# A change to a kernel

A Trainium2 kernel in raw Bass. Each change is traced through the code before it is run; then its result is given, and at the end why.

## The inputs

From the reference program:

~~~python
D_MODEL = 1024
BATCH = 1
SEQ = 1024
DEPTH = 1
DEC_BATCH = 8
DEC_SEQ = 4
PAST_LEN = 2048
PAGE_SIZE = 128
D_MIX = D_MODEL
D_A = D_MIX // 2
D_B = D_MIX - D_A
H_A = 4
DV_A = D_A // H_A
DK_A = DV_A // 2
H_B = 4
DH_B = D_B // H_B
CONV_W = 4
CHUNK = 64
Q_BLOCK = 128
PLE_DIM = 256
EPS = 1e-6
D_IN = 4 * D_A + 3 * D_B
SPLITS = [D_A, 2 * D_A, 3 * D_A, 4 * D_A, 4 * D_A + D_B, 4 * D_A + 2 * D_B]
kernel_name = "hymba_diffattn_mlstm_step"
~~~

The reference program's inputs, by name, type and shape:

~~~text
x_prompt: float32 [1, 1024, 1024]
x_sample: float32 [8, 4, 1024]
cache_k: float32 [1, 160, 128, 4, 128]
cache_v: float32 [1, 160, 128, 4, 128]
state_conv: float32 [1, 8, 3, 512]
state_C: float32 [1, 8, 4, 128, 128]
state_n: float32 [1, 8, 4, 128]
state_m: float32 [1, 8, 4]
page_table: int32 [8, 16]
p_prompt: float32 [1, 1, 1024, 256]
p_sample: float32 [1, 8, 4, 256]
norm_pre_g: float32 [1, 1024]
norm_post_g: float32 [1, 1024]
w_in: float32 [1, 1024, 3584]
lam_q1: float32 [1, 64]
lam_k1: float32 [1, 64]
lam_q2: float32 [1, 64]
lam_k2: float32 [1, 64]
attn_norm_g: float32 [1, 512]
conv_w: float32 [1, 4, 512]
conv_b: float32 [1, 512]
w_q_b: float32 [1, 4, 128, 128]
w_k_b: float32 [1, 4, 128, 128]
w_v_b: float32 [1, 4, 128, 128]
w_if: float32 [1, 1536, 8]
b_if: float32 [1, 8]
mlstm_norm_g: float32 [1, 512]
mlstm_skip: float32 [1, 512]
w_out: float32 [1, 1024, 1024]
ple_w: float32 [1, 256, 1024]
ple_gate_w: float32 [1, 1024, 1024]
ple_norm_g: float32 [1, 1024]
~~~

## The kernel

This version passes the check below. Parts that the changes do not touch are left out, as marked.

~~~python
import concourse.bass as bass
from concourse import mybir
from contextlib import ExitStack
F32 = mybir.dt.float32
F32R = mybir.dt.float32r
I32 = mybir.dt.int32
BF16 = mybir.dt.bfloat16
ALU = mybir.AluOpType
ACT = mybir.ActivationFunctionType
AX = mybir.AxisListType
P = 128
D = 1024
H = 4
DH = 128
SEQ = 1024
NSEQ, STEPS = 8, 4
SMP = NSEQ * STEPS
# ... lines 18 to 20 left out
CH = SEQ // P
# ... lines 22 to 25 left out
GP = 2
GROUPS = PAGES // GP
# ... lines 28 to 35 left out
QA, KA, VA, ZA, XB, OB, ZB = (4 * n for n in range(7))
# ... lines 37 to 39 left out
ORDER = [first + n for first in (XB, OB, ZB, QA, KA, VA, ZA) for n in range(4)]
PIECES = 4 * NT
EVENTS = 3 * NT
WEIGHTS = 2 * NT
WEIGHTS_DONE = [2 * w + 2 if w < NT else NT + w + 1 for w in range(WEIGHTS)]
XT = [(t * P, P) for t in range(CH)] + [(SEQ, SMP)]
HEAD = [0, 1, 2, 3, 8, 4, 5, 6, 7]
def bc(ap, n):
    return ap.rearrange("p (h o) -> p h o", o=1).broadcast_to([ap.shape[0], ap.shape[1], n])
def lead(ap, n):
    return ap.rearrange("p (o t) -> p o t", o=1).broadcast_to([ap.shape[0], n, ap.shape[1]])
FILLS = [(1, 0, 2, 1, 1, 1, 1)] + 3 * [(1, 1, 2, 1, 1, 1, 1)] + [(1, 0, 3, 3, 2, 2, 2), (1, 1, 3, 1, 1, 1, 2),
                                                               (1, 1, 3, 1, 1, 1, 2), (1, 1, 3, 1, 1, 2, 2)]
CONV_SAMPLE = 4 * H
CONV_FIRST = CONV_SAMPLE + 4 * H
# ... lines 55 to 62 stand in the diff
EXP_STEP = (IN_BATCH + 1, KEY_STEPS + 1)
COEF_STEP = (IN_BATCH + 6, KEY_STEPS + 8)
VALUE_STEP = [(IN_BATCH + 5, KEY_STEPS + 7)[m // IN_BATCH] + m % IN_BATCH for m in range(KEY_STEPS)]
AO_STEP = tuple(VALUE_STEP[IN_BATCH * (b + 1) - 1] + 1 for b in range(BATCHES))
NEW = PAGES // 4
TURNS = [(0, NEW), (0, 0), (0, 1), (0, 2), (0, 3), (1, 0), (1, NEW), (1, 1), (1, 2), (1, 3)]
TURN_STEP = {(b, t): (IN_BATCH + 4, KEY_STEPS + 5)[b] + (8 * t if t < NEW else b) for b, t in TURNS}
MERGE_STEP = AO_STEP[1] + 1
STEPS_OF_DECODE = MERGE_STEP + 3
VALUES_AT = {n: m for m, n in enumerate(VALUE_STEP)}
# ... lines 73 to 89 stand in the diff
def scored(m):
    return m + 1 + m // IN_BATCH
def stored(b, g):
    return (GROUPS + 1) * b + g + 1
def turned(b, t):
    return TURNS.index((b, t)) + 1
def program(nc, io):
    ctx = ExitStack()
    with ctx:
        def sb(name, shape, dt=F32):
            return ctx.enter_context(nc.sbuf_tensor(name, shape, dt))
        def sem(name):
            return ctx.enter_context(nc.semaphore(name))
        ps = ctx.enter_context(nc.psum_tensor("ps", [P, 8, 512], F32))
# ... lines 104 to 131 left out
        def tok(tile, t0, n, rows=slice(0, P)):
            if t0 >= SEQ:
                return U0[rows, tile, HALF + t0 - SEQ:HALF + t0 - SEQ + n]
            return U0[rows, tile, t0:t0 + n] if t0 < HALF else U1[rows, tile, t0 - HALF:t0 - HALF + n]
# ... lines 136 to 153 left out
        hhi.append(place("hhi1", [P, KC, HALF], F32R))
        hlo.append(place("hlo1", [P, KC, HALF], F32R))
# ... lines 156 to 158 left out
        assert top[0] <= nc.sbuf_usable_end, top[0]
        def h_cols(t):
            return (0, HALF) if t == CH else (t // H, t % H * P)
        def chunk_buffers(hf, first):
# ... lines 163 to 166 left out
            shapes.append(shapes.pop(3))
# ... lines 168 to 175 left out
        half_buffers.append(chunk_buffers(1, base))
        end_of_chunks = base + 33856
        assert top[0] <= end_of_chunks
# ... lines 179 to 183 left out
        Cs = place("Cs", [P, NSEQ * H, DH + 1])
        xpad = place("xpad", [P, H, NSEQ, 7])
        nrow = place("nrow", [SMP, DH])
        AblkS = place("AblkS", [P, H, SMP])
        DgS = place("DgS", [P, H, NSEQ])
        decS = place("decS", [P, H, NSEQ])
        g5 = place("g5", [H, 8, NSEQ, 5])
        gs = place("gs", [H, 6, SMP])
        boS = place("boS", [P, P])
        assert top[0] <= u1_end, (top[0], u1_end)
        top[0] = u0_base + ZA * FIRST * 4
        qmask = place("qmask", [P, NSEQ, H, SMP])
        kwm = place("kwm", [SMP, 2, H, DH])
        nout = place("nout", [SMP, DH])
        assert top[0] <= u0_base + XB * FIRST * 4
        crow = place("crow", [24, 512], offset=u0_base + ZA * FIRST * 4 + NSEQ * H * SMP * 4)
        top[0] = u0_base + ZA * FIRST * 4
# ... lines 201 to 213 left out
        mask_w = place("mask_w", [P, PART])
# ... lines 215 to 219 left out
        assert top[0] <= end_of_chunks, top[0]
        xbP = place("xbP", [3, 512], offset=base + 2 * CH * P * 4)
        kS = place("kS", [SMP, 512], offset=base + 2 * CH * P * 4 + 3 * PART * 4)
        xbS = place("xbS", [SMP, 512], offset=base + 2 * CH * P * 4 + 4 * PART * 4)
        top[0] = end_of_chunks
        ptab = place("ptab", [1, NSEQ * PAGES], I32)
        assert top[0] <= base + 2 * KC * FIRST * 4
        weights_in = top[0]
        Kr = place("Kr", [P, GROUPS, 512])
        S[0] = place("S0", [P, PAST + SMP])
        kTs = place("kTs", [P, 2, H, GP * PAGE])
        assert top[0] <= base + 2 * KC * (FIRST + HALF) * 4, top[0]
# ... lines 232 to 234 left out
        q8 = place("q8", [P, NSEQ, H, 32])
        assert top[0] <= nc.sbuf_usable_end, top[0]
# ... lines 237 to 239 left out
        assert top[0] <= u0_base + ZB * FIRST * 4
# ... lines 241 to 244 left out
        assert base + KC * D * 4 <= weights_in and weights_in + KC * D * 4 <= rest_of_tail
# ... lines 246 to 252 left out
        assert top[0] <= nc.sbuf_usable_end, top[0]
# ... lines 254 to 257 left out
                return r0[:, tile, HALF + t0 - SEQ:HALF + t0 - SEQ + n]
            return r0[:, tile, t0:t0 + n] if t0 < HALF else r1[:, tile, t0 - HALF:t0 - HALF + n]
        rows = [place(f"rows{n}", [P, D], offset=u0_base + VA * FIRST * 4 + n * D * 4) for n in range(2)]
        rows.append(place("rows2", [P, D], offset=u1_base + VA * HALF * 4))
        gpost = place("gpost", [P, D], offset=u1_base + VA * HALF * 4 + D * 4)
        half_k = KC // 2
        wgate = [place("wgate0", [P, half_k, D], offset=u0_base + XB * FIRST * 4),
                 place("wgate1", [P, half_k, D], offset=u1_base + XB * HALF * 4)]
        wgate_lo = [place("wgate_lo0", [P, half_k, D], F32R, offset=u0_base + XB * FIRST * 4),
                    place("wgate_lo1", [P, half_k, D], F32R, offset=u1_base + XB * HALF * 4)]
        wout_lo = place("wout_lo", [P, KC, D], F32R, offset=weights_in)
        wout_k = [wout[:, k, :] for k in range(KC)]
        wout_lo_k = [wout_lo[:, k, :] for k in range(KC)]
        wgate_k = [wgate[k // half_k][:, k % half_k, :] for k in range(KC)]
        wgate_lo_k = [wgate_lo[k // half_k][:, k % half_k, :] for k in range(KC)]
# ... lines 273 to 279 stand in the diff
            nd_ready cu_ready C_done obT_ready h_gated sq_ready hrs_ready hn_ready hTr_ready
            bo_t bo_done xsk_ready kt_ready vt_ready kt_stored vt_stored out_v_prompt score_pair
            row_min pexp w_done wT_ready wT_stored pv_ready psq prs on_ready onT_ready a_done wgate_in
            y_ready y_x prow_T prow_stored pw_ready x1T_ready gate_ready gate_sig t_done out_ready
            params_in out_sample out_state mean_ready w_step soft_step hist_in row_sq row_rs
            row_step plew_in gpost_in den_sq w_hi w_lo cat_hi cat_lo x1T_hi x1T_lo""".split()
        s = {n: sem(n) for n in names}
        once = {"pe": """vecT_ready hist_ready nT_ready weights_T folded s_q_proj s_k_proj s_v_proj s_gates s_kvtok s_sqk s_GT
            s_AB s_inter s_intra s_obT s_nrow s_hT state_ready krow_ready vrow_ready xbrow_ready last3_ready as_T_ready as_T2""",
                "act": """lam_exp vec_ready hist_stored n_stored qkT_stored wqk_stored s_q_stored s_k_stored s_vaug
            s_E s_nd_scaled s_sq s_nout state_stored krow_stored vrow_stored xbrow_stored last3_stored as_norm as_n2""",
                "dve": """lam_ready wvT_stored wg_stored xpad_new s_kw s_arg s_W s_nd s_hn s_bo as_done""",
                "pool": """ident_ready s_rs mask_w_zero mask_w_ready as_hrs"""}
        signal, done = {}, {}
        for engine, steps in once.items():
            steps_done = sem(f"{engine}_once")
            for n, name in enumerate(steps.split()):
# ... lines 297 to 310 left out
        def two(u):
            return 0 <= u < UNITS and PARTS[u] == 2
        def part_of(un, c):
            first = c * PART
            return first, min(PART, (tile_of(un) + 1) * P - first)
        block = ctx.enter_context(nc.Block())
        @block.sync
        def _(sp):
# ... lines 319 to 334 left out
            def load_heads(hf):
                for j, name in enumerate(("w_k_b", "w_v_b")):
# ... lines 337 to 341 left out
            for n, name in enumerate(("conv_b", "attn_norm_g", "mlstm_norm_g", "mlstm_skip")):
                sp.dma_start(vrow[16 + 4 * n:20 + 4 * n, :], io[name][0].rearrange("(c p) -> c p", p=P)
                             ).then_inc(s["params_in"], 16)
            for n, name in enumerate(("lam_q1", "lam_k1", "lam_q2", "lam_k2")):
# ... lines 346 to 365 left out
            sp.wait_ge(s["s_C"], NSEQ)
            put("out_sample", io["C_sample"][0].rearrange("b h d e -> d (b h) e"), Cs[:, :, 0:DH])
            put("out_sample", io["m_sample"][0].rearrange("b h -> h b"), g5[:, 4, :, STEPS],
                allow_slow_non_contiguous=True)
            sp.wait_ge(*done["s_nout"])
            put("out_sample", io["n_sample"][0].rearrange("b h d -> (b h) d"), nout[:, :])
# ... lines 372 to 378 left out
            for b in range(BATCHES):
                sp.dma_start(ptab[0:1, 64 * b:64 * b + 64].rearrange("o (g j k) -> o g j k", g=GROUPS, k=GP),
                             io["page_table"][PACK * b:PACK * b + PACK, :].rearrange("(o j) (g k) -> o g j k", o=1, k=GP)
# ... lines 382 to 389 left out
            def key_pages(n):
                if n % 4 == 0:
                    page[:] = nc.values_load_multi_w_load_instructions(
                        ptab[0:1, n * GP:n * GP + GROUPS], engines=[mybir.EngineType.SP], min_val=0, max_val=POOL - 1)[1]
                if n >= 4:
                    sp.wait_ge(s["k_used"], n - 3)
                for k in range(GP):
                    sp.dma_start(Kr[:, GP * (n % 4) + k, :],
                                 ck[bass.ds(page[GP * (n % 4) + k], 1), :, :].rearrange("o p d -> (o p) d")
# ... lines 399 to 402 left out
            for pos in range(POSITIONS):
                if pos < CH:
                    sp.wait_ge(s["kt_stored"], pos + 1)
                    sp.dma_start(kp[pos * P:(pos + 1) * P, :], ktok[:, pos, :]).then_inc(k_out[pos // H], 16)
                    sp.wait_ge(s["vt_stored"], pos + 1)
                    put("out_v_prompt", vp[pos * P:(pos + 1) * P, :], vtok[:, pos, :])
                for n in range(DECODED[pos - 1] if pos else 0, DECODED[pos]):
                    if n + 4 < KEY_STEPS:
                        key_pages(n + 4)
                if pos == CH - 1:
# ... lines 413 to 418 left out
                    put("out_sample", io["k_sample"][0].rearrange("b t h d -> (b t) (h d)"), kS[:, :])
                    sp.wait_ge(*done["vrow_stored"])
                    put("out_sample", io["v_sample"][0].rearrange("b t h d -> (b t) (h d)"), vS[:, :])
                    sp.wait_ge(*done["xbrow_stored"])
                    for b in range(NSEQ):
                        put("out_sample", io["conv_sample"][0, b], xbS[STEPS * b + 1:STEPS * b + STEPS, :])
                    sp.wait_ge(*done["last3_stored"])
                    put("out_sample", io["conv_prompt"][0, 0], xbP[:, :])
                    sp.wait_ge(s["vt_ready"], CH)
                    put("gpost_in", gpost[:, :], io["norm_post_g"][0:1, :].broadcast_to([P, D]))
            sp.wait_ge(s["pT_ready"], turned(0, 3))
            sp.wait_ge(s["scores_ready"], scored(KEY_STEPS - 1) + 1)
# ... lines 431 to 468 left out
            sp.wait_ge(s["out_sample"], 16 * (NSEQ + 6))
# ... lines 470 to 476 left out
        def _(pool):
# ... lines 478 to 492 left out
            for o, t in enumerate(HEAD):
# ... lines 494 to 502 left out
            nc.gpsimd.iota(iot[:, 8:12], pattern=[[8, PACK]], base=0, channel_multiplier=0).then_inc(s["iota_ready"], 1)
# ... lines 504 to 506 left out
            def own_columns(b, m):
                own = place_pack[:, b, :].rearrange("p (h s) -> p h s", h=H)[:, :, 16 * b:16 * b + 16]
                own = own.rearrange("p h (j t) -> p h j t", j=PACK)
                nc.gpsimd.affine_select(out=own, in_=own, compare_op=ALU.not_equal, fill=1.0, base=-STEPS * m,
                                        pattern=[[-32, H], [-8, PACK], [-1, STEPS]], channel_multiplier=1
# ... lines 512 to 514 left out
            nc.gpsimd.affine_select(out=seqmask, in_=seqmask, compare_op=ALU.is_ge, fill=0.0, base=0,
                                    pattern=[[-STEPS, NSEQ]], channel_multiplier=1).then_inc(s["masks_ready"], 1)
# ... lines 517 to 519 left out
            nc.gpsimd.affine_select(out=seqmask, in_=seqmask, compare_op=ALU.is_ge, fill=0.0,
                                    base=STEPS - 1, pattern=[[STEPS, NSEQ]], channel_multiplier=-1
                                    ).then_inc(s["masks_ready"], 1)
            nc.gpsimd.affine_select(out=mask_s.rearrange("s (b t) -> s b t", t=STEPS),
                                    in_=mask_t[0:SMP, 0:SMP].rearrange("s (b t) -> s b t", t=STEPS),
                                    compare_op=ALU.is_ge, fill=NEG, base=0, pattern=[[-STEPS, NSEQ], [0, STEPS]],
# ... lines 526 to 540 left out
            for b in range(NSEQ):
# ... lines 542 to 562 left out
            new_q = tok(slice(QA, QA + H), SEQ, SMP).rearrange("p h (b j t) -> p b j h t", b=BATCHES, t=STEPS)
            for m in range(2):
                for j in range(PACK):
# ... lines 566 to 573 left out
            nc.gpsimd.affine_select(out=mask_w[:, PART - P:PART], in_=mask_w[:, PART - P:PART], compare_op=ALU.is_ge,
# ... lines 575 to 579 left out
            def value_pages(q):
                if q % 4 == 0:
                    page[:] = nc.values_load_multi_w_load_instructions(
                        ptab[0:1, q * GP:q * GP + GROUPS], engines=[mybir.EngineType.Pool], min_val=0, max_val=POOL - 1)[1]
                if q >= 4:
                    pool.wait_ge(s["v_used"], q - 3)
                for k in range(GP):
                    nc.gpsimd.dma_start(Vr[:, GP * (q % 4) + k, :],
                                        cv[bass.ds(page[GP * (q % 4) + k], 1), :, :].rearrange("o p d -> (o p) d")
# ... lines 589 to 599 left out
            for pos in range(POSITIONS):
                u, phase = divmod(pos - CH, PHASES)
                if u >= 5 and u % H == 1 and phase == 2:
                    heads_root(u // H - 1)
                for n in range(DECODED[pos - 1] if pos else 0, DECODED[pos]):
                    q = FIRST_VALUES.index(n) if n in FIRST_VALUES else VALUES_AT.get(n - 1, KEY_STEPS) + 4
                    if q < KEY_STEPS:
# ... lines 607 to 614 left out
        def _(act):
# ... lines 616 to 636 left out
            def evict(e):
                act.wait_ge(s["piece_done"], e + 1)
                if e == 2 * NT - 8:
                    act.wait_ge(s["out_sample"], 16 * 3)
                    act.wait_ge(s["s_cu"], NSEQ)
# ... lines 642 to 689 left out
            copy(xpad[:, :, :, 0:3], ps[:, 4, 0:96].rearrange("p (h b j) -> p h b j", h=H, b=NSEQ), "hist_stored")
# ... lines 691 to 751 left out
            def chunk(i):
# ... lines 753 to 755 left out
                act.wait_ge(s["proj_ready"], 2 * i + 1)
                copy(qbT[:, :, :], ps[:, 5, :].rearrange("p (h t) -> p h t", h=H), "qk_stored")
# ... lines 758 to 803 left out
                    nc.scalar.preload_act_table_set("natural_log_exp_and_others")
            evict(EVENTS - 1)
            act.wait_ge(s["bo_done"], CH)
            act.wait_ge(*done["state_ready"])
            for b in range(2):
                last = nc.scalar.activation(Caug[:, 2 * b:2 * b + 2, :].rearrange("p h d -> p (h d)"), ps[:, 6 + b, 0:258], ACT.Copy,
                                            scale=KSCALE)
            last.then_inc(*signal["state_stored"])
            act.wait_ge(*done["krow_ready"])
            copy(kS[:, :], ps[0:SMP, 4, :], "krow_stored")
            act.wait_ge(*done["vrow_ready"])
            copy(vS[:, :], ps[0:SMP, 5, :], "vrow_stored")
            act.wait_ge(*done["xbrow_ready"])
            copy(xbS[:, :], ps[0:SMP, 6, :], "xbrow_stored")
            act.wait_ge(*done["last3_ready"])
# ... lines 819 to 824 stand in the diff
                    copy(pT[:, 4 * t:4 * t + 4, :], ps[:, 2, :].rearrange("p (k r) -> p k r", k=4), "pT_act")
                else:
# ... lines 827 to 833 stand in the diff
                if n in EXP_STEP:
                    b = EXP_STEP.index(n)
                    act.wait_ge(s["negmax_ready"], b + 1)
                    nc.scalar.activation(S[b][:, :], S[b][:, :], ACT.Exp, bias=negmax_s, accum_out=den_s[:, b:b + 1]
                                         ).then_inc(s["p_ready"], 1)
                for b, t in TURNS_AT[n]:
                    turn_out(b, t)
                if n == MERGE_STEP:
                    act.wait_ge(*done["as_T_ready"])
                    nc.scalar.activation(S[1][:, 0:P], ps[:, 0, 0:P], ACT.Square, scale=DH ** -0.5, accum_out=ss4[:, 0:1]
                                         ).then_inc(*signal["as_norm"])
                if n == MERGE_STEP + 1:
                    act.wait_ge(*done["as_hrs"])
                    copy(S[1][:, P:2 * P], ps[:, 0, 0:P], "as_n2", scale=rs4[:, 0:1])
            def keys_out(t):
                act.wait_ge(s["kt_ready"], t + 1)
                copy(ktok[:, t, :], ps[:, 4 + t % 2, :], "kt_stored")
                if t == 2:
                    gate_tiles(ZA, 0, ACT.Silu)
                if t == 3:
                    gate_tiles(ZA, 1, ACT.Silu)
                    nc.scalar.preload_act_table_set("natural_log_exp_and_others")
            def head_exp(u):
                i = u // H
                n, slot = (tile_of(u) + 1) * P, u % (2 * H)
# ... lines 859 to 871 left out
            def heads_square(i):
                act.wait_ge(s["pv_ready"], H * (i + 1))
                if i == 0:
                    act.wait_ge(s["out_sample"], 16 * (NSEQ + 6))
# ... lines 876 to 880 left out
            def attend(u, phase):
                if phase == 0 and two(u - 2):
                    weights_out(u - 2, 1)
                if phase == 1 and u < UNITS and not two(u):
# ... lines 885 to 887 left out
                if phase == 3 and 1 <= u <= UNITS:
# ... lines 889 to 891 left out
            for pos in range(POSITIONS):
                if pos < CH:
                    keys_out(pos)
                else:
                    attend(*divmod(pos - CH, PHASES))
                for n in range(DECODED[pos - 1] if pos else 0, DECODED[pos]):
# ... lines 898 to 900 left out
            def cat_part(j):
                t0, n = XT[j]
                nc.scalar.activation(rtok(slice(0, H), t0, n), tok(slice(ZA, ZA + H), t0, n), ACT.Copy)
                nc.scalar.activation(rtok(slice(H, 2 * H), t0, n), tok(slice(ZB, ZB + H), t0, n), ACT.Copy).then_inc(s["cat_hi"], 1)
            def x1_part(j):
                t0, n = XT[j]
                act.wait_ge(s["x1T_ready"], j + 1)
                for b in range(2):
                    last = nc.scalar.activation(rtok(slice(4 * b, 4 * b + 4), t0, n),
# ... lines 910 to 951 left out
        def _(dve):
# ... lines 953 to 1017 left out
            for j in range(PACK):
# ... lines 1019 to 1036 left out
            nc.vector.tensor_copy(xpad[:, :, :, 3:7], tok(slice(XB, XB + H), SEQ, SMP).rearrange("p h (b t) -> p h b t", t=STEPS)
# ... lines 1038 to 1099 left out
            gstep(nc.vector.tensor_tensor(by_seq(gs[:, 4, :]), g5[:, 6, :, 1:5], g5[:, 1, :, 0:1].broadcast_to([H, NSEQ, STEPS]),
                                          ALU.add))
            gstep(nc.vector.tensor_tensor(by_seq(gs[:, 5, :]), g5[:, 7, :, 1:5], g5[:, 6, :, 4:5].broadcast_to([H, NSEQ, STEPS]),
# ... lines 1103 to 1108 left out
            gstep(nc.vector.tensor_tensor(DgS[0:H, :, :], lead(by_seq(gs[:, 4, :])[:, :, 3], H), bc(ident[0:H, 0:H], NSEQ),
# ... lines 1110 to 1139 left out
            for n, bank in enumerate((4, 7)):
                half = nd[0:SMP, 2 * n:2 * n + 2, :].rearrange("p h d -> p (h d)")
                last = nc.vector.tensor_tensor(half, half, ps[0:SMP, bank, 0:258], ALU.add)
            last.then_inc(*signal["s_nd"])
            fill()
            def own_state(b):
# ... lines 1146 to 1153 left out
                if b + 2 < NSEQ:
# ... lines 1155 to 1157 left out
            for b in range(2, NSEQ):
# ... lines 1159 to 1177 left out
            for h in range(H):
                nc.vector.tensor_scalar(xchS[:, h, :], xchS[:, h, :], skip[:, h:h + 1], None, ALU.mult
                                        ).then_inc(s["s_bo_t"], 1)
# ... lines 1181 to 1187 left out
            dve.wait_ge(s["s_bo_t"], H)
            for h in range(H):
                nc.vector.scalar_tensor_tensor(out=boS[:, h * SMP:(h + 1) * SMP], in0=ps[:, 7, h * SMP:(h + 1) * SMP],
                                               scalar=mlstm_g[:, h:h + 1], in1=xchS[:, h, :],
                                               op0=ALU.mult, op1=ALU.add).then_inc(s["s_bo_t"], 1)
            fill()
            dve.wait_ge(s["s_bo_t"], 2 * H)
            dve.wait_ge(s["gated"], 2)
            z = tok(slice(ZB, ZB + H), SEQ, SMP)
            nc.vector.tensor_tensor(z, z, boS[:, :].rearrange("p (h t) -> p h t", h=H), ALU.mult).then_inc(*signal["s_bo"])
            def finish(i):
# ... lines 1199 to 1211 left out
                z = tok(slice(ZB, ZB + H), i * P, P)
                nc.vector.tensor_tensor(z, z, nd[:, :, 0:P], ALU.mult).then_inc(s["bo_done"], 1)
            def chunk(i):
# ... lines 1215 to 1219 left out
                dve.wait_ge(s["proj_ready"], 2 * i + 2)
# ... lines 1221 to 1224 left out
                nc.vector.tensor_copy(vaug[:, :, 0:DH], ps[:, 6, :].rearrange("p (h d) -> p h d", h=H)).then_inc(s["v_stored"], 1)
# ... lines 1226 to 1276 left out
                for n in range(2):
                    half = nd[:, 2 * n:2 * n + 2, :].rearrange("p h d -> p (h d)")
                    last = nc.vector.tensor_tensor(half, half, ps[:, 6 + n, 0:258], ALU.add)
# ... lines 1280 to 1315 left out
            def scores_out(b, g):
                k = GP * PAGE
                dve.wait_ge(s["scores_ready"], scored(IN_BATCH * b + PACK * g + PACK - 1) + (g == GROUPS - 1))
                if b and g == 0:
                    dve.wait_ge(s["negmax_ready"], b)
                nc.vector.tensor_scalar(S[b][:, g * k:(g + 1) * k], ps[:, 2, 0:k], 1.0, LOWEST,
                                        ALU.mult, ALU.max, accum_out=gmax[:, g:g + 1]).then_inc(s["s_stored"], 1)
                if g == GROUPS - 1:
                    new = S[b][:, PAST:PAST + SMP]
                    nc.vector.tensor_tensor(new, ps[:, 2, 384:384 + SMP], mask_pack[:, 16 - 16 * b:48 - 16 * b], ALU.add
                                            ).then_inc(s["s_stored"], 1)
                    dve.wait_ge(s["s_stored"], stored(b, GROUPS))
                    nc.vector.tensor_reduce(gmax[:, GROUPS:GROUPS + 1], new, AX.X, ALU.max).then_inc(s["soft_step"], 1)
                    dve.wait_ge(s["soft_step"], 3 * b + 1)
                    if b:
                        dve.wait_ge(s["p_ready"], b)
                    nc.vector.tensor_reduce(negmax_s, gmax[:, :], AX.X, ALU.max, negate=True).then_inc(s["negmax_ready"], 1)
            def own_coefficients(b):
# ... lines 1334 to 1337 left out
                nc.vector.tensor_scalar(den, den, sign, None, ALU.mult).then_inc(s["soft_step"], 1)
                dve.wait_ge(s["soft_step"], 3 * b + 3)
                nc.vector.tensor_scalar(coef[:, PACK * b:PACK * b + PACK], rowmask, den, None, ALU.mult
                                        ).then_inc(s["coef_ready"], 1)
            def own_values(b):
                dve.wait_ge(s["v_used"], IN_BATCH * (b + 1))
                dve.wait_ge(s["coef_ready"], b + 1)
                for j in range(PACK):
                    out, own = ps[:, 3, j * DH:(j + 1) * DH], coef[:, PACK * b + j:PACK * b + j + 1]
                    if j == 0:
                        ins = nc.vector.tensor_scalar(AO[:, b, :], out, own, None, ALU.mult)
                    else:
                        dve.wait_ge(s["ao_step"], 3 * b + j)
                        ins = nc.vector.scalar_tensor_tensor(out=AO[:, b, :], in0=out, scalar=own, in1=AO[:, b, :],
# ... lines 1352 to 1366 stand in the diff
                    own_values(AO_STEP.index(n))
                if n == STEPS_OF_DECODE - 1:
                    dve.wait_ge(*done["as_T2"])
                    z = tok(slice(ZA, ZA + H), SEQ, SMP)
                    dve.wait_ge(s["gated"], 5)
                    nc.vector.tensor_tensor(z, z, ps[:, 1, 0:P].rearrange("p (h t) -> p h t", h=H), ALU.mult
                                            ).then_inc(*signal["as_done"])
            def values_out(t):
                dve.wait_ge(s["vt_ready"], t + 1)
                nc.vector.tensor_copy(vtok[:, t, :], ps[:, 6 + t % 2, :]).then_inc(s["vt_stored"], 1)
            def head_rows(u, c):
                n, slot = (tile_of(u) + 1) * P, u % (2 * H)
                pair = PARTS_BEFORE[u] + c
                first, k = part_of(u, c)
# ... lines 1381 to 1385 left out
                for m in range(2):
                    last = c == PARTS[u] - 1
# ... lines 1388 to 1393 left out
                    else:
                        nc.vector.tensor_tensor_reduce(pp[:, u % 2, m, first:first + k], score_part(m, k),
                                                       mask_w[:, PART - k:PART], -QSCALE,
                                                       st[:, slot, 6 + m:7 + m] if c else -LOWEST, ALU.add, ALU.min, least
                                                       ).then_inc(s["row_min"], 1)
            def head_weights(u):
                n, slot = (tile_of(u) + 1) * P, u % (2 * H)
                ratio = st[:, slot, 4:5]
                dve.wait_ge(s["pexp"], 2 * u + 2)
                nc.vector.reciprocal(ratio, st[:, slot, 3:4]).then_inc(s["w_step"], 1)
                dve.wait_ge(s["w_step"], 2 * u + 1)
                nc.vector.tensor_scalar(ratio, st[:, slot, 2:3], ratio, neg_lam, ALU.mult, ALU.mult).then_inc(s["w_step"], 1)
                dve.wait_ge(s["w_step"], 2 * u + 2)
                nc.vector.scalar_tensor_tensor(out=pp[:, u % 2, 0, 0:n], in0=pp[:, u % 2, 1, 0:n], scalar=ratio,
                                               in1=pp[:, u % 2, 0, 0:n], op0=ALU.mult, op1=ALU.add).then_inc(s["w_done"], 1)
            def heads_scale(i):
                dve.wait_ge(s["prs"], i + 1)
                nc.vector.scalar_tensor_tensor(out=on[:, i % 2, :].rearrange("p (h d) -> p h d", h=H),
                                               in0=ps[:, 7, :].rearrange("p (h d) -> p h d", h=H),
                                               scalar=EPS ** -0.5, in1=bc(si[:, i % 2, 8:12], DH), op0=ALU.mult, op1=ALU.mult
                                               ).then_inc(s["on_ready"], 1)
# ... lines 1415 to 1421 stand in the diff
                if phase == 0 and u < UNITS:
                    head_rows(u, 0)
                if phase == 0 and u >= 6 and u % H == 2:
                    heads_scale(u // H - 1)
                if phase == 1 and u >= 7 and u % H == 3:
                    heads_gate(u // H - 1)
                if phase == 1 and 1 <= u <= UNITS:
                    head_weights(u - 1)
                if phase == 2 and two(u):
                    head_rows(u, 1)
            for pos in range(POSITIONS):
                if pos < CH:
                    values_out(pos)
                else:
                    if pos == CH:
                        dve.wait_ge(*done["mask_w_ready"])
                    attend(*divmod(pos - CH, PHASES))
                for n in range(DECODED[pos - 1] if pos else 0, DECODED[pos]):
# ... lines 1440 to 1443 left out
            def cat_rest(j):
                t0, n = XT[j]
                dve.wait_ge(s["cat_hi"], j + 1)
                for b, tile in enumerate((ZA, ZB)):
                    z = tok(slice(tile, tile + H), t0, n)
                    last = low(rtok(slice((ZA, ZB)[b], (ZA, ZB)[b] + H), t0, n), z, rtok(slice(4 * b, 4 * b + 4), t0, n))
                last.then_inc(s["cat_lo"], 1)
            def x1_rest(j):
                t0, n = XT[j]
                dve.wait_ge(s["x1T_hi"], j + 1)
                for b in range(2):
                    last = low(rtok(slice((ZA, ZB)[b], (ZA, ZB)[b] + H), t0, n), ps[:, 4 + b, :].rearrange("p (k t) -> p k t", k=4)[:, :, 0:n],
                               rtok(slice(4 * b, 4 * b + 4), t0, n))
# ... lines 1457 to 1501 left out
        def _(pe):
# ... lines 1503 to 1514 left out
            def turn(out, in_, name=None):
                ins = nc.tensor.transpose(out, in_, ident[0:in_.shape[0], 0:in_.shape[0]])
                if name:
                    ins.then_inc(*(s[name], 1) if name in s else signal[name])
                return ins
            def piece(p):
# ... lines 1521 to 1529 left out
                if p < 2 * NT:
                    out, ks, hi, lo = ps[:, bank_of(e), 0:PIECE], range(KC), hhi[0], hlo[0]
                    cols = slice(part * PIECE, (part + 1) * PIECE)
                else:
                    out, ks, hi, lo = ps[:, bank_of(e), :], range(part * KC // 2, (part + 1) * KC // 2), hhi[1], hlo[1]
                    cols = slice(0, HALF)
# ... lines 1536 to 1562 left out
            for h in range(H):
                last = turn(ps[:, 4, h * 24:(h + 1) * 24], crow[:, h * P:(h + 1) * P])
            last.then_inc(*signal["hist_ready"])
            turn(ps[:, 5, 0:SMP], nrow[:, :], "nT_ready")
# ... lines 1567 to 1570 left out
            for bank, w in ((6, wq), (7, wkv[:, 0, :, :]), (4, wkv[:, 1, :, :])):
                for h in range(H):
                    last = turn(ps[:, bank, h * P:(h + 1) * P], w[:, h, :])
# ... lines 1574 to 1594 left out
            for h in range(H):
                last = mm(ps[0:SMP, 4, h * P:(h + 1) * P], tok(XB + h, SEQ, SMP), wkv[:, 1, h, :])
            last.then_inc(*signal["s_v_proj"])
            for g in range(2 * H):
                last = mm(ps[0:36, 5, 0:SMP], wg[:, g, :], xchS[:, g, :] if g < H else tok(XB + g - H, SEQ, SMP),
# ... lines 1600 to 1603 left out
            for h in range(H):
                last = turn(ps[0:SMP, 6, h * P:(h + 1) * P], kbT[:, h, 0:SMP])
# ... lines 1606 to 1613 left out
            turn(ps[0:SMP, 5, 0:P], G[:, 0:SMP])
# ... lines 1615 to 1617 left out
            pe.wait_ge(s["q8_ready"], NSEQ)
            pe.wait_ge(s["s_gate_exp"], 7)
            pe.wait_ge(*done["s_kw"])
            for h in range(H):
                for b in range(NSEQ):
                    last = mm(ps[0:SMP, 5 + h // 2, 129 * (h % 2):129 * (h % 2) + 129], qmask[:, b, h, :],
                              Cs[:, H * b + h, :], b == 0, b == NSEQ - 1)
# ... lines 1625 to 1645 left out
            for b in range(2, NSEQ):
                fill()
                own_update(b)
            pe.wait_ge(s["s_C"], NSEQ - 1)
            pe.wait_ge(s["gated"], 1)
            for h in range(H):
                last = turn(ps[0:SMP, 5, h * P:(h + 1) * P], tok(OB + h, SEQ, SMP))
            last.then_inc(*signal["s_obT"])
            fill(2)
            pe.wait_ge(s["s_C"], NSEQ)
            turn(ps[0:SMP, 6, 0:DH], Cs[:, :, DH], "s_nrow")
            pe.wait_ge(*done["s_hn"])
            for h in range(H):
                last = turn(ps[:, 7, h * SMP:(h + 1) * SMP], nd[0:SMP, h, 0:DH])
            last.then_inc(*signal["s_hT"])
            fill()
            def finish(i):
# ... lines 1663 to 1666 left out
                else:
                    pe.wait_ge(s["v_stored"], i + 2)
                for h in range(H):
                    last = turn(ps[:, 6, h * P:(h + 1) * P], nd[:, h, 0:DH])
                last.then_inc(s["hTr_ready"], 1)
            def chunk(i):
# ... lines 1673 to 1686 left out
                last.then_inc(s["proj_ready"], 1)
                for h in range(H):
                    last = turn(ps[:, 4, h * P:(h + 1) * P], x[h])
# ... lines 1690 to 1696 left out
                for h in range(H):
                    last = mm(ps[:, 6, h * P:(h + 1) * P], tok(XB + h, i * P, P), wkv[:, 1, h, :])
                last.then_inc(s["proj_ready"], 1)
                if i == 0:
                    pe.wait_ge(*done["s_bo"])
                for g in range(2 * H):
                    last = mm(ps[0:36, 7, 0:P], wg[:, g, :], x[g] if g < H else tok(XB + g - H, i * P, P),
# ... lines 1704 to 1709 left out
                pe.wait_ge(s["qk_stored"], i + 1)
                pe.wait_ge(s["v_stored"], i + 1)
# ... lines 1712 to 1719 left out
                turn(ps[:, 7, 0:P], G[:, :])
# ... lines 1721 to 1741 left out
                for h in range(H):
                    last = turn(ps[:, 6, h * P:(h + 1) * P], tok(OB + h, i * P, P))
# ... lines 1744 to 1751 left out
                chunk(i)
            finish(CH - 1)
            pe.wait_ge(s["C_done"], CH)
            pe.wait_ge(s["bo_done"], CH)
            for h in range(H):
                last = mm(ps[:, 6 + h // 2, 129 * (h % 2):129 * (h % 2) + 129], wkv_[1][:, 0, h, :], Caug[:, h, :])
            last.then_inc(*signal["state_ready"])
            for bank, tile, t0, n, name in ((4, KA, SEQ, SMP, "krow_ready"), (5, VA, SEQ, SMP, "vrow_ready"),
                                            (6, XB, SEQ, SMP, "xbrow_ready"), (7, XB, SEQ - 3, 3, "last3_ready")):
                if bank == 6:
                    pe.wait_ge(*done["state_stored"])
                for h in range(H):
                    last = turn(ps[0:n, bank, h * P:(h + 1) * P], tok(tile + h, t0, n))
                last.then_inc(*signal[name])
# ... lines 1766 to 1779 stand in the diff
                pe.wait_ge(s["kT_dve"], m + 1)
                if m == 0:
                    pe.wait_ge(s["q8_ready"], NSEQ + 2 * PACK)
                elif j == 0:
                    pe.wait_ge(s["s_stored"], stored(b, g) - 1)
                    turns = [turned(*bt) for bt in TURNS if TURN_STEP[bt] <= m]
                    if turns:
                        pe.wait_ge(s["pT_act"], turns[-1])
                for h in range(H):
                    last = mm(ps[32 * h:32 * h + 32, 2, 0:GP * PAGE], q8[:, PACK * b + j, h, :], kTs[:, m % 2, h, :],
                              j == 0, j == PACK - 1)
                last.then_inc(s["scores_ready"], 1)
                if g == GROUPS - 1 and j == PACK - 1:
                    for jj in range(PACK):
                        for h in range(H):
                            last = mm(ps[32 * h:32 * h + 32, 2, 384:384 + SMP], q8[:, PACK * b + jj, h, :],
                                      tok(KA + h, SEQ, SMP), jj == 0, jj == PACK - 1)
                    last.then_inc(s["scores_ready"], 1)
            def turn_weights(b, t):
                pe.wait_ge(s["p_ready"], b + 1)
                if t == NEW:
                    if b:
                        pe.wait_ge(s["ao_ready"], b)
                    turn(ps[0:SMP, 3, 0:P], S[b][:, PAST:PAST + SMP], "pT_ready")
# ... lines 1804 to 1806 left out
                else:
                    pe.wait_ge(s["s_stored"], stored(1, GROUPS))
                    if t:
                        pe.wait_ge(s["pT_act"], turned(b, t) - 1)
                for k in range(4):
                    last = turn(ps[:, 2, k * P:(k + 1) * P], S[b][:, (4 * t + k) * P:(4 * t + k + 1) * P])
                last.then_inc(s["pT_ready"], 1)
            def values(m):
                b, v, j = key_step(m)
                pe.wait_ge(v_in[m % 4], 32 * (m // 4 + 1))
                if m % IN_BATCH == 0:
                    pe.wait_ge(s["pT_act"], turned(b, NEW))
                    pe.wait_ge(*done["vrow_stored"])
                    for h in range(H):
                        mm(ps[32 * h:32 * h + 32, 3, :].rearrange("p (j d) -> p j d", j=PACK),
                           pT[0:SMP, PAGES, 32 * h:32 * h + 32], lead(vS[:, h * DH:(h + 1) * DH], PACK))
                if j == 0:
                    pe.wait_ge(s["pT_act"], turned(b, v // 2))
                for n in range(GP):
                    for h in range(H):
                        last = mm(ps[32 * h:32 * h + 32, 3, j * DH:(j + 1) * DH], pT[:, GP * v + n, 32 * h:32 * h + 32],
                                  Vr[:, GP * (m % 4) + n, h * DH:(h + 1) * DH], False, v == GROUPS - 1 and n == GP - 1,
# ... lines 1829 to 1842 stand in the diff
                        last = mm(ps[:, 0, 0:P], place_pack[:, b, :], AO[:, b, :], b == 0, b == BATCHES - 1)
                    last.then_inc(*signal["as_T_ready"])
                if n == MERGE_STEP + 1:
                    pe.wait_ge(*done["as_n2"])
                    turn(ps[:, 1, 0:P], S[1][:, P:2 * P], "as_T2")
            def prompt_keys_and_values(t):
                if t < 2:
                    pe.wait_ge(*done[("krow_stored", "vrow_stored")[t]])
                    pe.wait_ge(*done[("xbrow_stored", "last3_stored")[t]])
                else:
                    pe.wait_ge(s["kt_stored"], t - 1)
                    pe.wait_ge(s["vt_stored"], t - 1)
                for h in range(H):
                    last = turn(ps[:, 4 + t % 2, h * P:(h + 1) * P], tok(KA + h, t * P, P))
                last.then_inc(s["kt_ready"], 1)
                for h in range(H):
                    last = turn(ps[:, 6 + t % 2, h * P:(h + 1) * P], tok(VA + h, t * P, P))
                last.then_inc(s["vt_ready"], 1)
            def head_scores(u, c):
                i, h = tile_of(u), u % H
# ... lines 1863 to 1866 left out
                for m in range(2):
                    half = slice(64 * m, 64 * m + 64)
                    last = mm(score_part(m, k), tok(QA + h, i * P, P, half), tok(KA + h, first, k, half))
                last.then_inc(s["score_pair"], 1)
            def head_turn(u, c):
# ... lines 1872 to 1878 left out
                for q in range(k // P):
                    last = turn(ps[:, 6, q * P:(q + 1) * P], pp[:, u % 2, 0, first + q * P:first + (q + 1) * P])
                last.then_inc(s["wT_ready"], 1)
            def head_values(u):
# ... lines 1883 to 1886 left out
                tile = tile_of(u)
# ... lines 1888 to 1891 left out
            def heads_back(i):
                pe.wait_ge(s["on_ready"], i + 1)
                pe.wait_ge(s["wT_stored"], PARTS_BEFORE[min(H * i + 6, UNITS)])
                for h in range(H):
                    last = turn(ps[:, 6, h * P:(h + 1) * P], on[:, i % 2, h * P:(h + 1) * P])
                last.then_inc(s["onT_ready"], 1)
            def attend(u, phase):
                if phase == 0:
                    if two(u):
                        head_scores(u, 1)
                    elif u + 1 < UNITS:
                        head_scores(u + 1, 0)
                if phase == 1 and 2 <= u < UNITS + 2:
# ... lines 1905 to 1907 left out
                if phase == 2 and 1 <= u <= UNITS:
                    head_turn(u - 1, 0)
                if phase == 3:
                    if two(u) and u + 1 < UNITS:
# ... lines 1912 to 1914 left out
            for pos in range(POSITIONS):
                if pos < CH:
                    prompt_keys_and_values(pos)
                else:
                    if pos == CH:
# ... lines 1920 to 1922 left out
                    attend(*divmod(pos - CH, PHASES))
                for n in range(DECODED[pos - 1] if pos else 0, DECODED[pos]):
                    decode(n)
            def by_weights(j, bank, w, fresh, name):
                t0, n = XT[j]
                for k in range(KC):
# ... lines 1929 to 1931 left out
                    lo = rtok((ZA, ZB)[k // H] + k % H, t0, n)
                    w_hi, w_lo = wh[:, k, :], w[k]
                    for step, (part, weights) in enumerate(((hi, w_hi), (hi, w_lo), (lo, w_hi))):
# ... lines 1935 to 1946 left out
            def turn_x1(j):
# ... lines 1948 to 1951 left out
                for k in range(KC):
                    last = turn(ps[:, 4 + k // 4, (k % 4) * P:(k % 4) * P + n], rows[j % 3][0:n, k * P:(k + 1) * P])
                last.then_inc(s["x1T_ready"], 1)
            def turn_p(j):
# ... lines 1956 to 1959 left out
                for k in range(2):
                    last = turn(ps[:, 6, k * P:k * P + n], prow[0:n, k * P:(k + 1) * P])
# ... lines 1962 to 1990 left out
OUTS = [("y_prompt", (1, SEQ, D)), ("y_sample", (NSEQ, STEPS, D)), ("k_prompt", (1, 1, SEQ, H, DH)),
        ("v_prompt", (1, 1, SEQ, H, DH)), ("conv_prompt", (1, 1, 3, H * DH)), ("C_prompt", (1, 1, H, DH, DH)),
        ("n_prompt", (1, 1, H, DH)), ("m_prompt", (1, 1, H)), ("k_sample", (1, NSEQ, STEPS, H, DH)),
        ("v_sample", (1, NSEQ, STEPS, H, DH)), ("conv_sample", (1, NSEQ, 3, H * DH)),
        ("C_sample", (1, NSEQ, H, DH, DH)), ("n_sample", (1, NSEQ, H, DH)), ("m_sample", (1, NSEQ, H))]
def kernel(**inputs):
# ... lines 1997 to 2009 left out
    return tuple(r.results[0][f"out_{name}"] for name, _ in OUTS)
~~~

## The check

Each version is built for the chip and then run in the instruction-level simulator with its race detector on. The run must end, and the outputs must be finite and agree with the reference within bounds. A version can fail by a data race, a semaphore race, a deadlock, NaN or inf, wrong values, a read of memory that it has not written, or a refusal by the build. The simulator fills memory that was never written with NaN and refuses most reads of bytes that still belong to an earlier tile.

## Change 1, to the kernel above

~~~diff
--- before.py
+++ after.py
@@ -55,8 +55,11 @@
 CONV_SECOND = CONV_FIRST + 4 * H + 3 * H
 UNITS = CH * H
 PART = 512
-PARTS = [-(-(CH - u // H) * P // PART) for u in range(UNITS)]
+TILES = [0, 1, 2, 3, 7, 6, 5, 4]
+PARTS = [-(-(TILES[u // H] + 1) * P // PART) for u in range(UNITS)]
 PARTS_BEFORE = [sum(PARTS[:u]) for u in range(UNITS + 1)]
+def tile_of(u):
+    return TILES[u // H]
 BATCHES, PACK = 2, 4
 KEY_STEPS = NSEQ * GROUPS
 IN_BATCH = PACK * GROUPS
@@ -73,17 +76,22 @@
 TURNS_AT = {n: [bt for bt in TURNS if TURN_STEP[bt] == n] for n in range(STEPS_OF_DECODE)}
 FIRST_VALUES = [20 + 3 * q for q in range(4)]
 PHASES = 4
-BUSY_UNITS = UNITS + 2
-COST = [1.75 * (n < KEY_STEPS) + 0.65 * (n in VALUES_AT) + 0.45 * len(TURNS_AT[n]) for n in range(AO_STEP[1])]
-SHARES = 2 * [0.0] + 6 * [2.5] + [4.4 / PHASES for _ in range(BUSY_UNITS * PHASES)] + 2 * PHASES * [0.0]
-POSITIONS = len(SHARES)
-DECODED = []
+COST = [1.55 * (n < KEY_STEPS) + 0.65 * (n in VALUES_AT) + 0.45 * len(TURNS_AT[n]) for n in range(AO_STEP[1])]
+PAGES_AT = [(n < KEY_STEPS) + (n in VALUES_AT) for n in range(AO_STEP[1])]
+ATTEND = CH * [0.95] + [(0.2 + 0.72 * (tile_of(u) + 1)) / PHASES if u < UNITS else 0.3
+                        for u in range(UNITS + 4) for _ in range(PHASES)]
+POSITIONS = len(ATTEND)
+DECODED, clock = [], 0.0
 for pos in range(POSITIONS):
-    reached = sum(SHARES[:pos + 1]) / sum(SHARES) * sum(COST) + 0.01
-    DECODED.append(sum(sum(COST[:n + 1]) <= reached for n in range(len(COST)))
-                   + min(4, max(0, (pos + 1 - CH - BUSY_UNITS * PHASES) // 2)))
-def tile_of(u):
-    return CH - 1 - u // H
+    clock += ATTEND[pos]
+    n = DECODED[-1] if pos else 0
+    most = (1 if n < KEY_STEPS else 3) + n
+    while n < min(len(COST), most) and clock >= 2.5 + 2.0 * sum(PAGES_AT[:n + 1]):
+        clock += COST[n]
+        n += 1
+    if n == len(COST) and pos >= POSITIONS - 2 * PHASES:
+        n += (pos - (POSITIONS - 2 * PHASES)) // 2 + 1
+    DECODED.append(max(n, DECODED[-1] if pos else 0))
 def key_step(m):
     b, r = divmod(m, IN_BATCH)
     return b, r // PACK, r % PACK
@@ -273,7 +281,7 @@
         names = """masks_ready gpre_in sumsq_ready rstd_ready h_ready hT_ready hhi_ready hlo_ready whi_ready wlo_ready
             piece_done u_stored gated ag_ready iota_ready lam_sum wqkv_in ptab_in cs_in conv_step silu_ready
             zero_ready q8_ready s_gate_step s_gate_exp s_kwm s_cu s_C s_h_gated
-            s_bo_t pT_ready pT_act proj_ready qk_stored v_stored k_used v_used kT_act kT_dve
+            s_bo_t pT_ready pT_act proj_ready qk_stored v_stored k_turned k_used v_used kT_act kT_dve
             scores_ready s_stored negmax_ready p_ready coef_ready ao_ready ao_step
             gates_ready kvtok_ready sqk_ready gate_step gate_exp rows_exp GT_ready
             AB_ready gt_stored kw_ready arg_ready E_ready W_ready inter_ready intra_ready nd_scaled
@@ -819,6 +827,8 @@
             copy(xbP[:, :], ps[0:3, 7, :], "last3_stored")
             def turn_out(b, t):
                 act.wait_ge(s["pT_ready"], turned(b, t))
+                if turned(b, t) == 1:
+                    act.wait_ge(s["out_sample"], 16 * (NSEQ + 6))
                 if b:
                     act.wait_ge(s["v_used"], 8 * t + 8 if t < NEW else 1)
                 if t < NEW:
@@ -827,7 +837,7 @@
                     copy(pT[0:SMP, PAGES, :], ps[0:SMP, 3, 0:P], "pT_act")
             def decode(n):
                 if n < KEY_STEPS:
-                    act.wait_ge(s["k_used"], n + 1)
+                    act.wait_ge(s["k_turned"], n + 1)
                     if n >= 2:
                         act.wait_ge(s["scores_ready"], scored(n - 2))
                     copy(kTs[:, n % 2, 0:2, :], ps[:, 0, :].rearrange("p (h k) -> p h k", h=2), "kT_act")
@@ -1352,15 +1362,15 @@
                                                              op0=ALU.mult, op1=ALU.add)
                     ins.then_inc(s["ao_ready" if j == PACK - 1 else "ao_step"], 1)
             def decode(n):
-                if 1 <= n <= KEY_STEPS and n % PACK == 0:
-                    b, g, j = key_step(n - 1)
-                    scores_out(b, g)
                 if n < KEY_STEPS:
                     dve.wait_ge(s["k_used"], n + 1)
                     if n >= 2:
                         dve.wait_ge(s["scores_ready"], scored(n - 2))
                     nc.vector.tensor_copy(kTs[:, n % 2, 2:4, :], ps[:, 1, :].rearrange("p (h k) -> p h k", h=2)
                                           ).then_inc(s["kT_dve"], 1)
+                if 1 <= n <= KEY_STEPS and n % PACK == 0:
+                    b, g, j = key_step(n - 1)
+                    scores_out(b, g)
                 if n in COEF_STEP:
                     own_coefficients(COEF_STEP.index(n))
                 if n in AO_STEP:
@@ -1415,7 +1425,7 @@
             def heads_gate(i):
                 dve.wait_ge(s["onT_ready"], i + 1)
                 dve.wait_ge(s["gated"], 6)
-                z = tok(slice(ZA, ZA + H), (CH - 1 - i) * P, P)
+                z = tok(slice(ZA, ZA + H), TILES[i] * P, P)
                 nc.vector.tensor_tensor(z, z, ps[:, 6, :].rearrange("p (h t) -> p h t", h=H), ALU.mult
                                         ).then_inc(s["a_done"], 1)
             def attend(u, phase):
@@ -1766,14 +1776,14 @@
             pe.wait_ge(s["u_stored"], EVENTS)
             def keys(n):
                 pe.wait_ge(k_in[n % 4], 32 * (n // 4 + 1))
-                if n >= 1:
-                    pe.wait_ge(s["kT_act"], n)
-                    pe.wait_ge(s["kT_dve"], n)
-                for h in range(H):
-                    for k in range(GP):
-                        last = turn(ps[:, h // 2, ((h % 2) * GP + k) * P:((h % 2) * GP + k + 1) * P],
-                                    Kr[:, GP * (n % 4) + k, h * P:(h + 1) * P])
-                last.then_inc(s["k_used"], 1)
+                for half, (stored_half, turned_half) in enumerate((("kT_act", "k_turned"), ("kT_dve", "k_used"))):
+                    if n >= 1:
+                        pe.wait_ge(s[stored_half], n)
+                    for h in range(2):
+                        for k in range(GP):
+                            last = turn(ps[:, half, (h * GP + k) * P:(h * GP + k + 1) * P],
+                                        Kr[:, GP * (n % 4) + k, (2 * half + h) * P:(2 * half + h + 1) * P])
+                    last.then_inc(s[turned_half], 1)
             def scores(m):
                 b, g, j = key_step(m)
                 pe.wait_ge(s["kT_act"], m + 1)
@@ -1829,14 +1839,14 @@
                                   skip_group_check=True)
                 last.then_inc(s["v_used"], 1)
             def decode(n):
+                if n < KEY_STEPS:
+                    keys(n)
                 if 1 <= n <= KEY_STEPS:
                     scores(n - 1)
-                if n < KEY_STEPS:
-                    keys(n)
+                if n in VALUES_AT:
+                    values(VALUES_AT[n])
                 for b, t in TURNS_AT[n]:
                     turn_weights(b, t)
-                if n in VALUES_AT:
-                    values(VALUES_AT[n])
                 if n == MERGE_STEP:
                     pe.wait_ge(s["ao_ready"], BATCHES)
                     for b in range(BATCHES):
~~~

### Trace

1. The hunks in order.
 - Constants: `TILES` reorders the attended tiles, and `PARTS` and `tile_of` follow it.
 - Schedule: `COST`, `ATTEND`, `POSITIONS` and `DECODED` decide which decode steps each engine runs at each position.
 - Semaphore `k_turned` is new.
 - ACT `turn_out` gains a wait on `out_sample`, and ACT `decode` waits on `k_turned`.
 - DVE `decode` puts the kTs copy before `scores_out`.
 - `heads_gate` indexes by `TILES[i]`.
 - PE `keys` is split into halves, banks 0 and 1.
 - PE `decode` order becomes keys, scores, values, turns.

2. Names and constants. `k_turned` is in `names`, so it is created. `GROUPS` is 8 (the 16-page table with GP=2), so IN_BATCH=32 and KEY_STEPS=64. VALUE_STEP is 37..68 and 71..102, so AO_STEP=(69,103). MERGE_STEP=104 and STEPS_OF_DECODE=107. Steps 0..106 must all run.

3. Split `keys`: can a bank be overwritten early? Half 0 writes bank 0 after `kT_act` >= n, and ACT reads bank 0 after `k_turned` >= n+1. Half 1 writes bank 1 after `kT_dve` >= n, and DVE reads bank 1 after `k_used` >= n+1. `h // 2` was 0 for heads 0,1 and 1 for heads 2,3, so the column and Kr indices match the old ones. The last half increments `k_used` after every read of Kr, and the Trainium skill (TensorE page) has matmuls complete in program order, so SP may refill Kr. No fault.

4. Can keys before scores form a cycle? For n=4, PE runs keys(4), needing copies of step 3. Those need `k_turned` 4 (ACT) or `k_used` 4 (DVE) and scored(1), issued by PE in steps 3 and 2. PE then runs scores(3), which needs kT 4. DVE copies step 4 (needs `k_used` 5, scored(2)), then `scores_out(0,0)` needs scored(3), already issued. scores(4) on PE at n=5 waits for `s_stored` from DVE step 4, which precedes DVE step 5. Slot m%2 of kTs is rewritten only after scored(m-2). At n=32 the same holds, with one extra increment after m=31, which scored(32)=34 counts. The order closes.

5. Values before turns: does any value need a turn of its own step? Turns for b=0 are at 36, 44, 52, 60, with values first using them at 37, 45, 53, 61. For b=1 they are at 69, 77, 85, 93 and NEW at 70, used from 71, 79, 87, 95. Each turn is at least one step earlier. The turn at 44 writes bank 2 after scores(43), the last of its group. scores(44) waits `pT_act`, since 44 <= 44. The b=0 wait before the bank 2 turn is among left-out lines; its position relative to DVE step 44 is feasible, since keys(44) and scores(43) precede it.

6. The new `out_sample` wait at turn 1. The printed puts total 3 + 2 + 8 + 1 (`conv_prompt`, by the count 14 that SP also waits for), and SP issues the last at pos 7. ACT meets the wait at step 36. At most one step per position runs while n < 64, so step 36 is past pos 35. SP needs nothing from it. It closes.

7. Reordered tiles. Units 0..15 have one part (tiles 0..3, at most 512 columns) and units 16..31 have two. PE phase 0 of u=15 runs `head_scores(16, 0)`, and u=16 runs `head_scores(16, 1)`, so no unit is missed. `heads_gate` writes the tile that `tile_of` names. The choice of bank inside `score_part` is left out and stays undecided.

8. Does `DECODED` still reach 107? POSITIONS = 8 + 36*4 = 152, so the tail begins at pos 144. The first loop trips have clock 0.95, 1.90, 2.85, 3.80, 4.75. Step 0 needs 2.5+2=4.5, so it is placed at pos 4, and n grows by at most one per position.

9. A middle trip: step 63 needs 2.5 + 2*91 = 184.5. Earlier cost is 63*1.55 + 26*0.65 + 5*0.45 = 116.8, so ATTEND must sum to 67.7. After tiles 0..3 it is 7.6+32 = 39.6, and after tile 7 (through pos 87) 63.44. So step 63 falls near pos 91. No backlog remains, since steps with both pages need 1.8 of ATTEND each.

10. The last counted step: step 102 needs 2.5 + 2*128 = 258.5. Total cost is 64*1.55 + 64*0.65 + 10*0.45 = 145.3, and 144.65 without that step, so ATTEND must reach 113.85. ATTEND through pos 135 is 7.6 + 6.4 + 103.68 = 117.68, with 0.95 per position in tile 4. Through pos 131 it is 113.88. So n becomes 103 at about pos 131, well before 144. A shift of a position or two would not alter that.

11. The tail. For pos 132..143, n = 103 and the `if` is false. At pos 144, `n == len(COST)` holds and `n += 0 // 2 + 1` gives 104. At pos 145, n starts from `DECODED[-1]` = 104. The `while` does not run, and `104 == 103` is false, so 104 is appended again. The same happens at 146 up to 151. The formula adds a growing offset to 103, yet n already carries the previous offset, so the equality fails after its first use. The final `DECODED` is 104, where the old form added `min(4, ...)` to 103 and reached 107.

12. What is skipped: every engine's loop is `range(DECODED[pos - 1]..., DECODED[pos])`, so steps 0..103 run. Step 104 holds PE's `as_T_ready` matmuls and ACT's `as_norm`. Step 105 holds `as_n2` and `as_T2`. Step 106 (`STEPS_OF_DECODE - 1`) holds DVE's `as_done`. The PE loop is printed whole after its `attend` call, with no later decode call. So `as_T_ready`, `as_T2` and `as_done` are never incremented.

13. Is anything waiting? `as_done` orders the product into `tok(ZA.., SEQ, SMP)` before ACT's `cat_part(8)` reads that slice on another engine. The waiting line is left out, as is Pool's `as_hrs` wait on `as_norm`. The passing version needs such waits to be race-free. `as_done` is DVE's last once-step, so its count is unreachable. Its waiter halts, and the output projection and final stores behind it never finish.

14. Weighing. The key split, reorder and `out_sample` wait close. The riskiest unseen place is bank use at the change from one to two parts. The truncated schedule is certain on every run. If no engine waited on the merge, the sample rows would instead be wrong, but the cross-engine dependence makes a hang the forecast.

Verdict before the run: it deadlocks (chance of passing: 4 in 100).

### Result

The version deadlocked.

~~~text
DeadlockException: Deadlock detected!
simulate(): machine quiescent with 42 timeline(s) still parked — deadlock:
  core 0 I-13352: parked on SemWait { wait: SyncWait { sync_type: semaphore, id: 219, ant_name: Some("cat_lo"), wait_mode: sem_ge_imm, wait_value: Some(1), wait_reg: None }, receive_overhead_ns: 12 }
  core 0 I-2245: parked on SemWait { wait: SyncWait { sync_type: semaphore, id: 224, ant_name: Some("dve_once"), wait_mode: sem_ge_imm, wait_value: Some(11), wait_reg: None }, receive_overhead_ns: 0 }
  core 0 I-4443: parked on SemWait { wait: SyncWait { sync_type: semaphore, id: 210, ant_name: Some("row_sq"), wait_mode: sem_ge_imm, wait_value: Some(1), wait_reg: None }, receive_overhead_ns: 35 }
[cut]
~~~

## Trying a fix

Step 11 found it: the tail's equality holds once, so `DECODED` ends at 104, not 107. The message's `dve_once` wait for 11 is `as_done`, eleventh in DVE's list, signalled only in skipped step 106. The `cat_lo` and `row_sq` waits for 1 likely follow; the rest is cut.

~~~diff
--- before.py
+++ after.py
@@ -90,6 +90,6 @@
         clock += COST[n]
         n += 1
-    if n == len(COST) and pos >= POSITIONS - 2 * PHASES:
-        n += (pos - (POSITIONS - 2 * PHASES)) // 2 + 1
+    if n >= len(COST) and pos >= POSITIONS - 2 * PHASES:
+        n = len(COST) + (pos - (POSITIONS - 2 * PHASES)) // 2 + 1
     DECODED.append(max(n, DECODED[-1] if pos else 0))
 def key_step(m):
~~~

Positions 144 to 151 now give 104, 104, 105, 105, 106, 106, 107, 107, so steps 104 to 106 run and `as_done` reaches 11. The offset starts from `len(COST)` and cannot compound. The remaining risk is a second fault behind the hang: the left-out waits on `a_done`, or bank use under the new tile order, may rest on the old one. The count itself is certain, so a pass is likelier than not. Chance of passing: 80 in 100.

The patched version passed the check.

The run confirms that with `DECODED` ending at 107 the merge steps run and the program completes with good outputs; the patched version was not run on a chip. The patch cures the fault, adds no waits and gives up nothing of the change. The risk named for `a_done` and bank use did not show, though its left-out lines remain unread and no hunk was tested alone. That the `cat_lo` and `row_sq` waits follow from the missing `as_done` is inferred, because the lines that link them are left out.

## Why change 1 failed

A wait for a count whose increment the program never emits cannot be met; the code's ranges and the deadlock report bear this out. Before the change each entry was computed afresh from `pos`, with `min(4, ...)` added to a number that carried no earlier offset. A chip would hang as well: the Trainium skill's page on hangs names unsatisfiable semaphore waits as a cause.

The trace in hindsight. The forecast of a deadlock was right, and by the real cause. Step 11 decided it, on the count of step 10; step 12 listed the skipped work and step 13 named the semaphore. These steps hold.

Step 13 weighed whether any engine waits for the merge, which rested on left-out lines; the message settled it. Step 5 left the position of the wait before the first batch's turns open, and step 7 the choice of bank in `score_part`. Both edits remain in the patched version, and the check raised no fault there; the lines of that wait and of `score_part` are still not printed. The bound in step 8 of one step per position holds only while `n < KEY_STEPS`; from step 64 on `most` allows three, and steps 68 to 70 share one position. That does not change the counts of steps 10 and 11.

To carry over. When a build-time schedule carries its own last value forward, run its closing condition for the first two trips after it fires, and compare the final count with the number of steps the program must run.
